# Tail of the last FFN: the last three feature chunks of the second token half are computed token-major, with a reworked weight load, final norm and output scaling

A Trainium2 kernel in Tile, reviewed for correctness before it was run.

## The reference

~~~python
import math
import jax
import jax.numpy as jnp
from jax import lax
import numpy as np
D_MODEL = 1024
BATCH = 1
SEQ = 512
DEPTH = 2
N_MIXERS = 2
N_POOL_LAYERS = (DEPTH + 1) // 2
N_ATTN_LAYERS = DEPTH // 2
POOL_WINDOWS = (2, 4, 8, 16)
N_POOL_GROUPS = len(POOL_WINDOWS)
POOL_GC = D_MODEL // N_POOL_GROUPS
HEAD_DIM = 64
N_HEADS = D_MODEL // HEAD_DIM
N_KV_HEADS = 4
N_GROUPS = N_HEADS // N_KV_HEADS
WINDOW = 128
BLOCK = 128
QKV_DIM = (N_HEADS + 2 * N_KV_HEADS) * HEAD_DIM
D_FF = 2816
CONV_W = 3
RMS_EPS = 1e-6
kernel_name = "hybrid_pool_swa_sink_alibi_convffn"
def rms_norm(x, g):
    xf = x.astype(jnp.float32)
    y = xf * lax.rsqrt(jnp.mean(xf * xf, axis=-1, keepdims=True) + RMS_EPS)
    return (y * g.astype(jnp.float32)).astype(x.dtype)
def alibi_slopes(n_heads):
    h = jnp.arange(1, n_heads + 1, dtype=jnp.float32)
    return jnp.exp2(-8.0 / n_heads * h)
def pool_mixer(h, w, b, scale):
    B, S, D = h.shape
    hf = h.astype(jnp.float32)
    csum = jnp.cumsum(hf, axis=1)
    t1 = jnp.arange(1, S + 1)
    outs = []
    for gi, win in enumerate(POOL_WINDOWS):
        sl = slice(gi * POOL_GC, (gi + 1) * POOL_GC)
        c = csum[..., sl]
        lo = jnp.pad(c, ((0, 0), (win, 0), (0, 0)))[:, :S]
        count = jnp.minimum(t1, win).astype(jnp.float32)
        mean = (c - lo) / count[None, :, None]
        outs.append(mean - hf[..., sl])
    p = jnp.stack(outs, axis=2).astype(h.dtype)
    y = jnp.einsum('bsgc,gcd->bsgd', p, w) + b
    return y.reshape(B, S, D) * scale
def swa_sink_attention(h, w_qkv, b_qkv, sinks, w_o):
    B, S, _ = h.shape
    nb = S // BLOCK
    qkv = h @ w_qkv + b_qkv
    q = qkv[..., :N_HEADS * HEAD_DIM].reshape(B, nb, BLOCK, N_KV_HEADS, N_GROUPS, HEAD_DIM)
    k = qkv[..., N_HEADS * HEAD_DIM:(N_HEADS + N_KV_HEADS) * HEAD_DIM].reshape(B, S, N_KV_HEADS, HEAD_DIM)
    v = qkv[..., (N_HEADS + N_KV_HEADS) * HEAD_DIM:].reshape(B, S, N_KV_HEADS, HEAD_DIM)
    def band(t):
        tp = jnp.pad(t, ((0, 0), (BLOCK, 0), (0, 0), (0, 0)))[:, :S]
        prev = tp.reshape(B, nb, BLOCK, N_KV_HEADS, HEAD_DIM)
        cur = t.reshape(B, nb, BLOCK, N_KV_HEADS, HEAD_DIM)
        return jnp.concatenate([prev, cur], axis=2)
    kb, vb = band(k), band(v)
    scores = jnp.einsum('bnqkgd,bnskd->bnkgqs', q, kb).astype(jnp.float32) * (HEAD_DIM ** -0.5)
    qi = jnp.arange(BLOCK)[:, None]
    kj = jnp.arange(2 * BLOCK)[None, :]
    dist = qi + BLOCK - kj
    key_pos = jnp.arange(nb)[:, None] * BLOCK - BLOCK + jnp.arange(2 * BLOCK)[None, :]
    mask = ((dist >= 0) & (dist < WINDOW))[None] & (key_pos >= 0)[:, None, :]
    slopes = alibi_slopes(N_HEADS).reshape(N_KV_HEADS, N_GROUPS)
    bias = -slopes[:, :, None, None] * dist.astype(jnp.float32)[None, None]
    scores = jnp.where(mask[None, :, None, None], scores + bias, -jnp.inf)
    sink = sinks.astype(jnp.float32).reshape(N_KV_HEADS, N_GROUPS)[None, None, :, :, None, None]
    m = jnp.maximum(jnp.max(scores, axis=-1, keepdims=True), sink)
    p = jnp.exp(scores - m)
    denom = jnp.sum(p, axis=-1, keepdims=True) + jnp.exp(sink - m)
    probs = (p / denom).astype(v.dtype)
    o = jnp.einsum('bnkgqs,bnskd->bnqkgd', probs, vb).reshape(B, S, N_HEADS * HEAD_DIM)
    return o @ w_o
def conv_glu_ffn(h, w_in, conv_w, conv_b, w_out):
    u = h @ w_in
    c = lax.conv_general_dilated(
        u, conv_w[:, None, :].astype(u.dtype), window_strides=(1,),
        padding=[(CONV_W - 1, 0)], dimension_numbers=('NWC', 'WIO', 'NWC'),
        feature_group_count=2 * D_FF) + conv_b
    a, g = c[..., :D_FF], c[..., D_FF:]
    return (a * jax.nn.silu(g)) @ w_out
def setup_inputs(seed: int = 0) -> dict:
    key = jax.random.key(seed)
    ks = jax.random.split(key, 16)
    f32 = jnp.float32
    nrm = lambda k, shape, s: jax.random.normal(k, shape, f32) * s
    return {
        "x": nrm(ks[0], (BATCH, SEQ, D_MODEL), 1.0),
        "pool_w": nrm(ks[1], (N_POOL_LAYERS, N_POOL_GROUPS, POOL_GC, POOL_GC), POOL_GC ** -0.5),
        "pool_b": nrm(ks[2], (N_POOL_LAYERS, N_POOL_GROUPS, POOL_GC), 0.02),
        "pool_scale": 1.0 + nrm(ks[3], (N_POOL_LAYERS, D_MODEL), 0.05),
        "attn_w_qkv": nrm(ks[4], (N_ATTN_LAYERS, D_MODEL, QKV_DIM), D_MODEL ** -0.5),
        "attn_b_qkv": nrm(ks[5], (N_ATTN_LAYERS, QKV_DIM), 0.02),
        "attn_sinks": nrm(ks[6], (N_ATTN_LAYERS, N_HEADS), 0.5),
        "attn_w_o": nrm(ks[7], (N_ATTN_LAYERS, N_HEADS * HEAD_DIM, D_MODEL), (N_HEADS * HEAD_DIM) ** -0.5),
        "norm_mix": 1.0 + nrm(ks[8], (DEPTH, D_MODEL), 0.05),
        "norm_ffn": 1.0 + nrm(ks[9], (DEPTH, D_MODEL), 0.05),
        "ffn_w_in": nrm(ks[10], (DEPTH, D_MODEL, 2 * D_FF), D_MODEL ** -0.5),
        "ffn_conv_w": nrm(ks[11], (DEPTH, CONV_W, 2 * D_FF), CONV_W ** -0.5),
        "ffn_conv_b": nrm(ks[12], (DEPTH, 2 * D_FF), 0.02),
        "ffn_w_out": nrm(ks[13], (DEPTH, D_FF, D_MODEL), D_FF ** -0.5),
        "norm_f": 1.0 + nrm(ks[14], (D_MODEL,), 0.05),
    }
def reference(x, pool_w, pool_b, pool_scale, attn_w_qkv, attn_b_qkv, attn_sinks, attn_w_o,
              norm_mix, norm_ffn, ffn_w_in, ffn_conv_w, ffn_conv_b, ffn_w_out, norm_f):
    h = x
    for i in range(DEPTH):
        hn = rms_norm(h, norm_mix[i])
        j = i // N_MIXERS
        if i % N_MIXERS == 0:
            mix = pool_mixer(hn, pool_w[j], pool_b[j], pool_scale[j])
        else:
            mix = swa_sink_attention(hn, attn_w_qkv[j], attn_b_qkv[j], attn_sinks[j], attn_w_o[j])
        h = h + mix
        hn = rms_norm(h, norm_ffn[i])
        h = h + conv_glu_ffn(hn, ffn_w_in[i], ffn_conv_w[i], ffn_conv_b[i], ffn_w_out[i])
    return rms_norm(h, norm_f)
_drawn_inputs = setup_inputs
def setup_inputs(seed=0):
    import zlib
    import numpy as np
    out = dict(_drawn_inputs(seed))
    spreads = {}
    factors = {'pool_b': 2.841, 'attn_b_qkv': 4.116, 'attn_sinks': 3.635, 'ffn_conv_b': 3.384}
    for name, (base, spread) in spreads.items():
        noise = np.random.default_rng([zlib.crc32(name.encode()), seed]).standard_normal(out[name].shape)
        drawn = base * np.exp(spread * noise) if base else spread * noise
        out[name] = jnp.asarray(drawn.astype(out[name].dtype))
    for name, factor in factors.items():
        out[name] = (out[name] * factor).astype(out[name].dtype)
    return out
~~~

## The kernel before

This version passed the check below.

~~~python
from contextlib import ExitStack
import concourse.bass as bass
import concourse.tile as tile
from concourse import mybir
from concourse._compat import with_exitstack
from concourse.masks import make_identity
F32 = mybir.dt.float32
F32R = mybir.dt.float32r
I32 = mybir.dt.int32
AF = mybir.ActivationFunctionType
ALU = mybir.AluOpType
AX = mybir.AxisListType
P = 128
D = 1024
S = 512
NC = D // P
NT = S // P
WINDOWS = (2, 4, 8, 16)
BW = P + 16
FF = 2816
NF = FF // P
NFH = NF // 2
HD = 64
NH = 16
NKV = 4
EPS = 1e-6
MASKED = -1.0e32
V_PB = 0
V_PS = V_PB + NC
V_NM = V_PS + NC
V_NFF = V_NM + 2 * NC
V_NFIN = V_NFF + 2 * NC
V_BQKV = V_NFIN + NC
V_CW = V_BQKV + 12
V_CB = V_CW + 2 * 3 * 2 * NF
V_BV = V_CB + 2 * 2 * NF
V_SINK = V_BV + 256
NV = V_SINK + NH
@with_exitstack
def trunk(ctx: ExitStack, tc: tile.TileContext, x_tok, x_t, vecs, w_pool, w_kq, w_v, w_o, w_in, w_out, out_a, out_b):
    nc = tc.nc
    V, A, G, T = nc.vector, nc.scalar, nc.gpsimd, nc.tensor
    PSUM = bass.MemoryType.PSUM
    cst = ctx.enter_context(tc.tile_pool(name="cst", bufs=1))
    wp = ctx.enter_context(tc.tile_pool(name="wp", bufs=4))
    xp = ctx.enter_context(tc.tile_pool(name="xp", bufs=NC))
    sm = ctx.enter_context(tc.tile_pool(name="sm", bufs=2))
    def small(pool, n, words, dt=F32, **kw):
        return pool.tile([P, words], dt, **kw)[:, :n]
    pp = ctx.enter_context(tc.tile_pool(name="pp", bufs=1, space=PSUM))
    banks = [pp.tile([P, S], F32, name=f"bank{i}") for i in range(8)]
    rings = {}
    def bank(tag):
        rings[tag].append(rings[tag].pop(0))
        return banks[rings[tag][-1]]
    def mm3(ps, w, x, start, stop, **kw):
        (wh, wl), (xh, xl) = w, x
        T.matmul(ps, lhsT=wh, rhs=xh, start=start, stop=False, **kw)
        T.matmul(ps, lhsT=wh, rhs=xl, start=False, stop=False, **kw)
        T.matmul(ps, lhsT=wl, rhs=xh, start=False, stop=stop, **kw)
    def fetch(src, n, name):
        raw = wp.tile([P, 1024], F32, tag="raw", name=f"{name}_raw", bufs=3)
        nc.sync.dma_start(raw[:, :n], src)
        return raw
    def weights(src, n, name, eng=None, raw=None):
        raw = raw or fetch(src, n, name)
        h = wp.tile([P, 1024], F32R, tag="wh", name=f"{name}_h")
        l = wp.tile([P, 1024], F32R, tag="wl", name=f"{name}_l")
        A.activation(h[:, :n], raw[:, :n], AF.Copy)
        (eng or V).tensor_tensor(l[:, :n], raw[:, :n], h[:, :n].bitcast(F32), ALU.subtract)
        return h, l
    def part(w, k, m=P):
        return tuple(t[:, k * m : (k + 1) * m] for t in w)
    def in_weights(layer, j, s, eng=None, raw=None):
        return weights(w_in[layer, j, s], D, f"wi{layer}_{j}_{s}", eng, raw)
    def out_weights(layer, half, m):
        w = [
            weights(w_out[layer, half, m, :, a * P : b * P], (b - a) * P, f"wo{layer}_{half}_{m}_{a}")
            for a, b in ((0, 6), (6, NFH))
        ]
        return [part(w[k // 6], k % 6) for k in range(NFH)]
    def kept_weights(layer, half, m):
        res = []
        for a in range(0, NFH, 4):
            n = (min(a + 4, NFH) - a) * P
            raw = fetch(w_out[layer, half, m, :, a * P : a * P + n], n, f"wk{m}_{a}")
            h = xp.tile([P, S], F32R, tag="xh", name=f"wk{m}_{a}_h")
            l = xp.tile([P, S], F32R, tag="xl", name=f"wk{m}_{a}_l")
            A.activation(h[:, :n], raw[:, :n], AF.Copy)
            V.tensor_tensor(l[:, :n], raw[:, :n], h[:, :n].bitcast(F32), ALU.subtract)
            res += [part((h, l), k) for k in range(n // P)]
        return res
    eps = small(cst, 1, 32, name="eps")
    V.memset(eps, EPS)
    def load_root(x, name):
        A.activation(small(sm, 1, 32, tag="root", name=name), x, AF.Sqrt)
    load_root(eps, "root0")
    first = tc.tile_pool(name="first", bufs=1)
    fst = first.__enter__()
    xt = fst.tile([P, NT, D], F32, name="xt")
    for i in range(NT):
        nc.sync.dma_start(xt[:, i, :], x_tok[i * P : (i + 1) * P, :])
    vec = small(cst, NV, -(-NV // 64) * 64, name="vec")
    wpool_raw = [fst.tile([P, 1024], F32, name=f"wpool{g}_raw") for g in range(2)]
    for g in range(2):
        nc.sync.dma_start(wpool_raw[g], w_pool[:, g * 1024 : (g + 1) * 1024])
    nc.sync.dma_start(vec, vecs)
    h = [xp.tile([P, S], F32, tag="h", name=f"h{c}") for c in range(NC)]
    def col(i):
        return vec[:, i : i + 1]
    ident = cst.tile([P, P], F32, name="ident")
    make_identity(nc, ident)
    rc = small(fst, 16, 64, name="rc")
    for t in range(15):
        G.memset(rc[:, t : t + 1], 1.0 / (t + 1))
    band = fst.tile([P, 8, BW], F32, name="band")
    for edge in (True, False):
        for g, w in enumerate(WINDOWS):
            b = band[:, 4 * edge + g, :]
            G.memset(b, 1.0 / w)
            G.affine_select(b, b, [[1, BW]], ALU.is_ge, 0.0, base=0, channel_multiplier=-1)
            G.affine_select(b, b, [[-1, BW]], ALU.is_ge, 0.0, base=w - 1, channel_multiplier=1)
            G.affine_select(b, b, [[1, BW]], ALU.not_equal, 1.0 / w - 1.0, base=0, channel_multiplier=-1)
            if edge:
                f = b[:, : w - 1]
                G.affine_select(f, rc[:, : w - 1], [[1, w - 1]], ALU.is_ge, 0.0, base=0, channel_multiplier=-1)
                G.tensor_tensor(f, f, ident[:, : w - 1], ALU.subtract)
    ones = cst.tile([P, P], F32, name="ones")
    G.memset(ones, 1.0)
    def rsqrt_mean(dst, ssq, n, root=False):
        def tmp(k, dt=F32):
            return small(sm, n, 16, dt, tag=f"rs_{k}", name=f"rs_{k}", bufs=4)
        v = tmp("v")
        y = tmp("y")
        if root:
            A.activation(y, ssq, AF.Sqrt, bias=eps, scale=1.0 / D)
            V.tensor_scalar(v, ssq, -0.5 / D, -0.5 * EPS, ALU.mult, ALU.add)
            V.reciprocal(y, y)
        else:
            V.tensor_scalar(v, ssq, 1.0 / D, EPS, ALU.mult, ALU.add)
            sh = tmp("i", I32)
            V.tensor_scalar(sh, v.bitcast(I32), 1, None, ALU.logical_shift_right)
            V.tensor_scalar(y.bitcast(I32), sh, -1.0, float(0x5F3759DF), ALU.mult, ALU.add)
            V.tensor_scalar(v, v, -0.5, None, ALU.mult)
        t = tmp("t")
        steps = 1 if root else 3
        for it in range(steps):
            z = dst if it == steps - 1 else y
            if n == 1:
                V.scalar_tensor_tensor(t, y, y, v, ALU.mult, ALU.mult)
            else:
                V.tensor_tensor(t, y, y, ALU.mult)
                V.tensor_tensor(t, t, v, ALU.mult)
            V.scalar_tensor_tensor(z, t, 1.5, y, ALU.add, ALU.mult)
    class Norm:
        def __init__(self, name):
            self.name = name
            self.acc = None
        def square(self, c, lo, hi):
            sq = sm.tile([P, S], F32, tag="sq", name=f"{self.name}_sq{c}_{lo}")
            A.activation(sq[:, lo:hi], h[c][:, lo:hi], AF.Square)
            return sq
        def add(self, c, lo=0, hi=S, eng=G):
            if self.acc is None:
                self.acc = sm.tile([P, S], F32, tag="sqa", name=f"{self.name}_acc", bufs=1)
                A.activation(self.acc[:, lo:hi], h[c][:, lo:hi], AF.Square)
                return
            sq = self.square(c, lo, hi)
            eng.tensor_tensor(self.acc[:, lo:hi], self.acc[:, lo:hi], sq[:, lo:hi], ALU.add)
        def stats(self, ps, tiles=range(NT)):
            n = len(tiles)
            for i, j in enumerate(tiles):
                T.matmul(ps[:, 2 * i : 2 * i + 2], lhsT=self.acc[:, j * P : (j + 1) * P], rhs=ones[:, :2], start=True, stop=True)
            r = small(sm, NT, 32, tag="r", name=f"{self.name}_r")
            rsqrt_mean(r[:, :n], ps[:, : 2 * n].rearrange("p (a b) -> p a b", b=2)[:, :, 0], n)
            return r
        def spread(self, ps, r, tiles=range(NT)):
            dg = sm.tile([P, S], F32, tag="sq", name=f"{self.name}_d")
            for i, j in enumerate(tiles):
                sl = slice(j * P, (j + 1) * P)
                V.tensor_scalar(dg[:, sl], ident, r[:, i : i + 1], None, ALU.mult)
                T.matmul(ps[:, sl], lhsT=ones, rhs=dg[:, sl], start=True, stop=True)
            rb = sm.tile([P, S], F32, tag="rb", name=f"{self.name}_rb", bufs=1)
            lo, hi = tiles[0] * P, (tiles[-1] + 1) * P
            A.activation(rb[:, lo:hi], ps[:, lo:hi], AF.Copy)
            return rb
    def split_scaled(src, g, name):
        xh = xp.tile([P, S], F32R, tag="xh", name=f"{name}_h")
        xl = xp.tile([P, S], F32R, tag="xl", name=f"{name}_l")
        A.activation(xh, src, AF.Copy, scale=g)
        V.scalar_tensor_tensor(xl, src, g, xh.bitcast(F32), ALU.mult, ALU.subtract)
        return xh, xl
    def pool_mixer(norm, xs, ws):
        r0 = small(fst, NT, 32, name="r0")
        ss0 = small(fst, NT, 32, name="ss0")
        warm = small(fst, BW, 192, name="warm")
        V.memset(warm, 0.0)
        for i in range(12):
            T.matmul(banks[-1][:, :BW], lhsT=warm[:, :P], rhs=warm, start=True, stop=True)
        for i in range(NT):
            junk = fst.tile([P, D], F32, tag="junk", name=f"junk{i}")
            A.activation(junk, xt[:, i, :], AF.Square, accum_out=ss0[:, i : i + 1])
            rsqrt_mean(r0[:, i : i + 1], ss0[:, i : i + 1], 1, root=True)
            V.tensor_scalar(xt[:, i, :], xt[:, i, :], r0[:, i : i + 1], None, ALU.mult)
            n = min(BW, S - i * P)
            for c in range(NC):
                T.matmul(
                    banks[c][:, i * P : i * P + n],
                    lhsT=xt[:, i, c * P : (c + 1) * P],
                    rhs=band[:, (0 if i else 4) + c // 2, :n],
                    start=(i == 0),
                    stop=(i == NT - 1),
                    skip_group_check=True,
                )
        wpool = []
        for g in range(4):
            raw = wpool_raw[g // 2][:, (g % 2) * 512 : (g % 2 + 1) * 512]
            hh = fst.tile([P, 512], F32R, name=f"wpool{g}_h")
            ll = fst.tile([P, 512], F32R, name=f"wpool{g}_l")
            A.activation(hh, raw, AF.Copy)
            G.tensor_tensor(ll, raw, hh.bitcast(F32), ALU.subtract)
            wpool.append((hh, ll))
        pre = [(0, 1), (0, 0), (1, 1), (1, 0)]
        raws = [fetch(w_in[0, j, t], D, f"wi0_{j}_{t}") for j, t in pre[:3]] + [None]
        for c in range(NC):
            nc.sync.dma_start(h[c], x_t[:, c, :])
        pool_x = []
        for c in range(NC):
            pool_x.append(split_scaled(banks[c], col(V_NM + c), f"px{c}"))
            if c % 2:
                ws.append(in_weights(0, *pre[c // 2], G, raws[c // 2]))
        bs = small(cst, NC, 64, name="bs")
        V.tensor_tensor(bs, vec[:, V_PB : V_PB + NC], vec[:, V_PS : V_PS + NC], ALU.mult)
        for c in range(NC):
            A.activation(h[c], h[c], AF.Identity, bias=bs[:, c : c + 1])
            g = c // 2
            ps = bank("ps")
            for k in range(2):
                w = tuple(t[:, k * 256 + (c % 2) * P :][:, :P] for t in wpool[g])
                mm3(ps, w, pool_x[2 * g + k], k == 0, k == 1)
            V.scalar_tensor_tensor(h[c], ps, col(V_PS + c), h[c], ALU.mult, ALU.add)
            xs.append(split_scaled(h[c], col(V_NFF + c), f"f0x{c}"))
            norm.add(c)
    def conv_chunk(fp, layer, ps, rb, m, name):
        u = fp.tile([P, S], F32, tag="u", name=f"{name}_u", bufs=3)
        V.tensor_tensor(u, ps, rb, ALU.mult)
        cw = [col(V_CW + (layer * 3 + t) * 2 * NF + m) for t in range(3)]
        t = fp.tile([P, S], F32, tag="t", name=f"{name}_t", bufs=4)
        A.activation(t, u, AF.Identity, bias=col(V_CB + layer * 2 * NF + m), scale=cw[2])
        V.scalar_tensor_tensor(t[:, 1:], u[:, : S - 1], cw[1], t[:, 1:], ALU.mult, ALU.add)
        V.scalar_tensor_tensor(t[:, 2:], u[:, : S - 2], cw[0], t[:, 2:], ALU.mult, ALU.add)
        return t
    def mlp_in(fp, layer, half, xs, norm, rb, ws0=None):
        todo = [(j, s) for j in range(half * NFH, (half + 1) * NFH) for s in (1, 0)]
        groups = [[t] for t in todo] if rb is not None else [todo[:4]] + [[t] for t in todo[4:]]
        z, conv, pend, r = [], {}, [], None
        for group in groups:
            ws = ws0 or [in_weights(layer, j, s) for j, s in group]
            ws0 = None
            pss = [bank("ps") for j, s in group]
            for k in range(NC):
                for w, ps in zip(ws, pss):
                    mm3(ps, part(w, k), xs[k], k == 0, k == NC - 1)
            pend += zip(group, pss)
            if rb is None:
                if r is None:
                    r = norm.stats(bank("aux"))
                    continue
                rb = norm.spread(bank("aux"), r)
            for (j, s), ps in pend:
                conv[s] = conv_chunk(fp, layer, ps, rb, s * NF + j, f"c{layer}_{j}_{s}")
                if s == 1:
                    A.activation(conv[1], conv[1], AF.Silu)
                    continue
                zz = fp.tile([P, S], F32, tag="zz", name=f"zz{layer}_{j}")
                V.tensor_tensor(zz, conv[0], conv[1], ALU.mult)
                zh = fp.tile([P, S], F32R, tag="zh", name=f"zh{layer}_{j}", bufs=NFH + 2)
                zl = fp.tile([P, S], F32R, tag="zl", name=f"zl{layer}_{j}", bufs=NFH + 2)
                A.activation(zh, zz, AF.Copy)
                V.tensor_tensor(zl, zz, zh.bitcast(F32), ALU.subtract)
                z.append((zh, zl))
            pend = []
        return z, rb
    def mlp_out(layer, half, z, after):
        for m in range(NC):
            w = out_weights(layer, half, m)
            ps = bank("ps")
            for k in range(NFH):
                mm3(ps, w[k], z[k], k == 0, k == NFH - 1)
            V.tensor_tensor(h[m], ps, h[m], ALU.add)
            if after is not None:
                after(m)
    norm0, norm1, norm2, norm3 = (Norm(f"n{i}") for i in range(4))
    xs0, xs1, xs2 = [], [], []
    def after0(m):
        xs1.append(split_scaled(h[m], col(V_NM + NC + m), f"ax{m}"))
        norm1.add(m)
    rings.update(ps=[0, 1, 2, 3, 4, 5], aux=[6, 7])
    ws0 = []
    pool_mixer(norm0, xs0, ws0)
    first.__exit__(None, None, None)
    with tc.tile_pool(name="fp0", bufs=2) as fp:
        z, rb = mlp_in(fp, 0, 0, xs0, norm0, None, ws0)
        mlp_out(0, 0, z, None)
        z, rb = mlp_in(fp, 0, 1, xs0, None, rb)
        mlp_out(0, 1, z, after0)
    rings.update(t=[6, 7], s=[2, 3, 4], pj=[5, 0], av=[1])
    with tc.tile_pool(name="ap", bufs=2) as ap:
        dist = ap.tile([P, 2 * P], F32, name="dist", bufs=1)
        G.iota(dist, [[1, 2 * P]], base=-P, channel_multiplier=-1, allow_small_or_imprecise_dtypes=True)
        G.affine_select(dist, dist, [[-1, 2 * P]], ALU.is_ge, MASKED, base=P, channel_multiplier=1)
        G.affine_select(dist, dist, [[1, 2 * P]], ALU.is_gt, MASKED, base=0, channel_multiplier=-1)
        slopes = [2.0 ** (-8.0 / NH * (i + 1)) for i in range(NH)]
        qs = small(ap, NC, 32, name="qs", bufs=1)
        for i in range(NH):
            G.memset(qs[(i % 2) * HD : (i % 2 + 1) * HD, i // 2 : i // 2 + 1], HD**-0.5 / slopes[i])
        bqs = small(ap, NC, 32, name="bqs", bufs=1)
        V.tensor_tensor(bqs, vec[:, V_BQKV : V_BQKV + 8], qs, ALU.mult)
        vh = ap.tile([P, NT, 9 * HD], F32R, name="vh", bufs=1)
        vl = ap.tile([P, NT, 9 * HD], F32R, name="vl", bufs=1)
        for t in (vh, vl):
            G.memset(t.bitcast(F32), 0.0)
        nsink = small(ap, NH, 64, name="nsink", bufs=1)
        V.tensor_scalar(nsink, vec[:, V_SINK : V_SINK + NH], -1.0, None, ALU.mult)
        def proj(i, ps, ks=range(NC), w=None):
            w = w or weights(w_kq[i], D, f"kq{i}", G if i > 3 else V)
            for k in ks:
                mm3(ps, part(w, k), xs1[k], k == 0, k == NC - 1)
            return w
        kps = [bank("t") for c in range(2)]
        kw = [weights(w_kq[i], D, f"kq{i}") for i in range(2)]
        w0 = weights(w_kq[2], D, "kq2")
        wv = [weights(w_v[:, :1024], 1024, "wv0")]
        for k in range(NC):
            for c in range(2):
                proj(c, kps[c], [k], kw[c])
        r = norm1.stats(bank("av"))
        qps = bank("pj")
        proj(2, qps, w=w0)
        rb = norm1.spread(bank("s"), r)
        wv.append(weights(w_v[:, 1024:], 1024, "wv1"))
        vps = [bank("s") for a in range(2)]
        for j in range(NT):
            for k in range(NC):
                xk = tuple(t[:, j * P : (j + 1) * P] for t in xs1[k])
                wk = part(wv[k // 4], k % 4, 256)
                mm3(vps[j // 2][:, (j % 2) * 256 : (j % 2 + 1) * 256], xk, wk, k == 0, k == NC - 1)
        ku = []
        for c in range(2):
            u = ap.tile([P, S], F32, name=f"ku{c}", bufs=1)
            V.tensor_tensor(u, kps[c], rb, ALU.mult)
            V.tensor_scalar(u, u, col(V_BQKV + 8 + c), None, ALU.add)
            ku.append(u)
        def keys(n):
            src = slice((n % 2) * HD, (n % 2 + 1) * HD)
            dst = slice((1 - n % 2) * HD, (2 - n % 2) * HD)
            u = ku[n // 2]
            kh = ap.tile([P, S], F32R, tag="kh", name=f"kh{n}")
            kl = ap.tile([P, S], F32R, tag="kl", name=f"kl{n}")
            A.activation(kh[src], u[src], AF.Copy)
            V.tensor_tensor(kl[src], u[src], kh[src].bitcast(F32), ALU.subtract)
            A.activation(kh[dst], u[src], AF.Copy)
            V.tensor_copy(kl[dst], kl[src].bitcast(F32))
            return kh, kl
        def queries(c, ps):
            u = sm.tile([P, S], F32, tag="sq", name=f"q{c}_u")
            V.tensor_tensor(u, ps, rb, ALU.mult)
            A.activation(u, u, AF.Identity, scale=qs[:, c : c + 1], bias=bqs[:, c : c + 1])
            res = []
            for par in range(2):
                src = slice(par * HD, (par + 1) * HD)
                dst = slice((1 - par) * HD, (2 - par) * HD)
                t = ap.tile([P, S], F32R, tag="q", name=f"q{c}_{par}", bufs=8)
                A.activation(t[src], u[src], AF.Copy)
                V.tensor_tensor(t[dst], u[src], t[src].bitcast(F32), ALU.subtract)
                res.append(t)
            return res
        key = {0: keys(0)}
        q = {0: queries(0, qps)}
        qps = bank("pj")
        proj(3, qps)
        for j in range(NT):
            ps = vps[j // 2][:, (j % 2) * 256 : (j % 2 + 1) * 256]
            vv = ap.tile([P, 256], F32, tag="vv", name=f"vv{j}", bufs=1)
            V.scalar_tensor_tensor(vv, ps, r[:, j : j + 1], vec[:, V_BV : V_BV + 256], ALU.mult, ALU.add)
            dh, dl = (t[:, j, : 8 * HD].rearrange("p (n z d) -> p n z d", n=4, z=2)[:, :, 1, :] for t in (vh, vl))
            v4 = vv.rearrange("p (n d) -> p n d", n=4)
            A.activation(dh, v4, AF.Copy)
            V.tensor_tensor(dl, v4, dh.bitcast(F32), ALU.subtract)
        q[1] = queries(1, qps)
        oh = ap.tile([P, NC, S], F32R, name="oh", bufs=1)
        ol = ap.tile([P, NC, S], F32R, name="ol", bufs=1)
        wo_w, wo_ps = {}, {}
        def fill_q(c):
            st = {}
            for k in range(NC):
                if k == 0:
                    st["ps"] = bank("pj")
                    st["w"] = None
                st["w"] = proj(2 + c, st["ps"], [k], st["w"])
                if k == NC - 1:
                    q[c] = queries(c, st["ps"])
                yield
        def wo_steps(m, ks):
            for k in ks:
                mm3(wo_ps[m], part(wo_w[m], k), (oh[:, k, :], ol[:, k, :]), k == 0, k == NC - 1)
                yield
        def fill_wo(m, tag, ks):
            if m not in wo_w:
                wo_w[m] = weights(w_o[m], D, f"wo{m}", G if m < 4 else V)
                wo_ps[m] = bank(tag)
            yield from wo_steps(m, ks)
        def work():
            for c in range(2, NC):
                for _ in fill_q(c):
                    yield 0
            for m, ks in ((0, range(4)), (1, range(4)), (0, range(4, 6)), (1, range(4, 6))):
                yield 2 * ks.stop
                for _ in fill_wo(m, "pj", ks):
                    yield 2 * ks.stop
            for m in range(2, 4):
                yield NU
                for _ in fill_wo(m, "s", range(6)):
                    yield NU
        units = [(n, b) for n in range(NKV) for b in range(NT)]
        NU = len(units)
        todo = work()
        need, done = [0], [0]
        def fill(upto, have):
            while done[0] < upto and need[0] <= have:
                need[0] = next(todo, 100)
                done[0] += 1
        def scores(n, b):
            w = P if b == 0 else 2 * P
            neg = small(ap, 4, 32, tag="neg", name=f"neg{n}{b}", bufs=3)
            den = small(ap, 4, 16, tag="den", name=f"den{n}{b}", bufs=3)
            es = small(ap, 4, 16, tag="es", name=f"es{n}{b}", bufs=3)
            sink = nsink[:, 4 * n : 4 * n + 4]
            kk = max(b - 1, 0) * P
            sc = []
            for pr in range(2):
                ps = bank("s")
                st = ap.tile([P, 2, 2 * P], F32, tag="sc", name=f"sc{n}{b}{pr}", bufs=6)
                for par in range(2):
                    o = ps[:, par * 256 : par * 256 + 256]
                    qt = q[2 * n + pr][par][:, b * P : (b + 1) * P]
                    for x, kt in enumerate(key[n]):
                        T.matmul(o, lhsT=qt, rhs=kt[:, kk : kk + 256], start=x == 0, stop=x == 1)
                for par in range(2):
                    i = 2 * pr + par
                    V.tensor_tensor_reduce(
                        out=st[:, par, :w],
                        in0=ps[:, par * 256 : par * 256 + w],
                        in1=dist[:, 2 * P - w :],
                        scale=-slopes[4 * n + i],
                        scalar=sink[:, i : i + 1],
                        op0=ALU.add,
                        op1=ALU.min,
                        accum_out=neg[:, i : i + 1],
                    )
                sc.append(st)
            G.tensor_tensor(es, neg, sink, ALU.subtract)
            heads = [sc[i // 2][:, i % 2, :w] for i in range(4)]
            for i, t in enumerate(heads):
                A.activation(t, t, AF.Exp, bias=neg[:, i : i + 1], scale=-1.0, accum_out=den[:, i : i + 1])
            A.activation(es, es, AF.Exp)
            V.tensor_tensor(den, den, es, ALU.add)
            V.reciprocal(den, den)
            for i, t in enumerate(heads):
                G.tensor_scalar(t, t, den[:, i : i + 1], 1.0, ALU.mult, ALU.mult)
            return sc
        def transposed(n, b, sc):
            pt = []
            for kb in range(1 if b == 0 else 2):
                ps = bank("t")
                for i in range(4):
                    T.transpose(ps[:, i * P : (i + 1) * P], sc[i // 2][:, i % 2, kb * P : (kb + 1) * P], ident)
                th = ap.tile([P, S], F32R, tag="th", name=f"th{n}{b}{kb}")
                tl = ap.tile([P, S], F32R, tag="tl", name=f"tl{n}{b}{kb}")
                A.activation(th, ps, AF.Copy)
                V.tensor_tensor(tl, ps, th.bitcast(F32), ALU.subtract)
                pt.append((th, tl))
            return pt
        def weighted(n, b, pt):
            ps = bank("av")[:, : 2 * P]
            steps = [(kb, par) for kb in range(len(pt)) for par in range(2)]
            for i, (kb, par) in enumerate(steps):
                j = b - len(pt) + 1 + kb
                c0 = (2 * n + 1) * HD - par * HD
                vw = tuple(t[:, j, c0 : c0 + P] for t in (vh, vl))
                px = tuple(t.rearrange("p (a z q) -> p a z q", a=2, z=2)[:, :, par, :] for t in pt[kb])
                mm3(ps, vw, px, i == 0, i == len(steps) - 1)
            p2 = ps.rearrange("p (a q) -> p a q", a=2)
            dh, dl = (t[:, 2 * n : 2 * n + 2, b * P : (b + 1) * P] for t in (oh, ol))
            A.activation(dh, p2, AF.Copy)
            V.tensor_tensor(dl, p2, dh.bitcast(F32), ALU.subtract)
        RATE = 4
        sc, pt = {}, {}
        for i in range(NU + 3):
            base = i * RATE
            have = max(i - 3, 0) if i < NU else NU
            if i < NU:
                n, b = units[i]
                if b == 0:
                    fill(2 * n * NC, 0)
                sc[i] = scores(n, b)
                if b == 2 and n + 1 < NKV:
                    key[n + 1] = keys(n + 1)
            fill(base + 2 * RATE / 3, have)
            if 0 <= i - 3 < NU:
                weighted(*units[i - 3], pt.pop(i - 3))
                have += 1
            if 0 <= i - 2 < NU:
                pt[i - 2] = transposed(*units[i - 2], sc.pop(i - 2))
            fill(base + RATE, have)
        fill(1000, NU)
        for m in range(NC):
            for _ in fill_wo(m, "t", range(6, NC) if m in wo_w else range(NC)):
                pass
            V.tensor_tensor(h[m], wo_ps[m], h[m], ALU.add)
            xs2.append(split_scaled(h[m], col(V_NFF + NC + m), f"f1x{m}"))
            norm2.add(m)
    HS = S // 2
    with tc.tile_pool(name="fp1", bufs=2) as fp:
        rings.update(ps=[5, 0, 1, 2, 3, 4], aux=[6, 7])
        z, rb = mlp_in(fp, 1, 0, xs2, norm2, None)
        mlp_out(1, 0, z, None)
        z, rb = mlp_in(fp, 1, 1, xs2, None, rb)
        rings.update(y=[6, 7], aux=[4, 5])
        tok = [[banks[2 * j + a] for a in range(2)] for j in range(2)]
        hg = [fp.tile([P, S], F32, tag="hg", name=f"hg{m}", bufs=NC) for m in range(NC)]
        def chunk(m, w, lo, hi):
            ps = bank("y")[:, lo:hi]
            for k in range(NFH):
                mm3(ps, w[k], tuple(t[:, lo:hi] for t in z[k]), k == 0, k == NFH - 1)
            V.tensor_tensor(h[m][:, lo:hi], ps, h[m][:, lo:hi], ALU.add)
            if hi == HS or m < NC - 1:
                scale_chunk(m, lo, hi)
        def scale_chunk(m, lo, hi):
            A.activation(hg[m][:, lo:hi], h[m][:, lo:hi], AF.Copy, scale=col(V_NFIN + m))
        def turn(m):
            for j in range(2):
                o = tok[j][m // 4][:, (m % 4) * P : (m % 4 + 1) * P]
                T.transpose(o, hg[m][:, HS + j * P : HS + (j + 1) * P], ident)
        NB = NC - 3
        for m in range(NB):
            chunk(m, out_weights(1, 1, m), 0, S)
            norm3.add(m)
            if m:
                turn(m - 1)
            else:
                load_root(norm3.acc[:, :1], "root1")
        w = {m: (kept_weights if m == NB else out_weights)(1, 1, m) for m in range(NB, NC)}
        for m in range(NB, NC):
            chunk(m, w[m], 0, HS)
            norm3.add(m, 0, HS)
            if m == NB:
                turn(NB - 1)
        for m in range(NB, NC):
            chunk(m, w[m], HS, S)
            if m == NB:
                ra = norm3.stats(bank("aux"), range(2))
            elif m == NB + 1:
                rb = norm3.spread(bank("aux"), ra, range(2))
                turn(NB)
                for c in range(NC):
                    o = fp.tile([P, HS], F32, tag="o", name=f"o{c}", bufs=4)
                    G.tensor_tensor(o, hg[c][:, :HS], rb[:, :HS], ALU.mult)
                    nc.sync.dma_start(out_a[c], o)
            if m < NC - 1:
                norm3.add(m, HS, S, V)
        turn(NC - 2)
        sq = norm3.square(NC - 1, HS, S)
        scale_chunk(NC - 1, HS, S)
        ps = bank("aux")
        for x, t in enumerate((norm3.acc, sq)):
            for j in range(2):
                T.matmul(
                    ps[:, 2 * j : 2 * j + 2],
                    lhsT=t[:, HS + j * P : HS + (j + 1) * P],
                    rhs=ones[:, :2],
                    start=x == 0 and j == 0,
                    stop=x == 1,
                    skip_group_check=True,
                )
        turn(NC - 1)
        r = small(sm, NT, 32, tag="r", name="n3b_r")
        for j in range(2):
            rsqrt_mean(r[:, j : j + 1], ps[:, 2 * j : 2 * j + 1], 1, root=True)
        for j in range(2):
            for a in range(2):
                o = fp.tile([P, S], F32, tag="ob", name=f"ob{j}{a}", bufs=4)
                if a:
                    A.activation(o, tok[j][a], AF.Copy, scale=r[:, j : j + 1])
                else:
                    V.tensor_scalar(o, tok[j][a], r[:, j : j + 1], None, ALU.mult)
                nc.sync.dma_start(out_b[j * P : (j + 1) * P, a * S : (a + 1) * S], o)
def kernel(**inputs):
    import numpy as np
    import concourse.bacc as bacc
    from concourse.bass_utils import run_bass_kernel_spmd
    a = {k: np.asarray(v) for k, v in inputs.items()}
    def cols(v):
        v = v.reshape(-1, v.shape[-1] // P, P)
        return v.transpose(2, 0, 1).reshape(P, -1)
    b_qkv = a["attn_b_qkv"][0]
    vecs = np.concatenate(
        [
            cols(a["pool_b"].reshape(1, D)),
            cols(a["pool_scale"]),
            cols(a["norm_mix"]),
            cols(a["norm_ffn"]),
            cols(a["norm_f"].reshape(1, D)),
            cols(b_qkv.reshape(1, -1)),
            cols(a["ffn_conv_w"].reshape(6, 2 * FF)),
            cols(a["ffn_conv_b"]),
            np.broadcast_to(b_qkv[None, -256:], (P, 256)),
            np.broadcast_to(a["attn_sinks"], (P, NH)),
        ],
        axis=1,
    )
    def tiles(w, k, m):
        n = w.shape[1] // m
        return w.reshape(k, P, n, m).transpose(2, 1, 0, 3).reshape(n, P, k * m)
    x = a["x"][0]
    w_qkv = a["attn_w_qkv"][0]
    kq = tiles(w_qkv[:, :1280], NC, P)
    w_in = np.stack([tiles(w, NC, P).reshape(2, NF, P, D).transpose(1, 0, 2, 3) for w in a["ffn_w_in"]])
    w_out = np.stack([np.stack([tiles(w[i * FF // 2 : (i + 1) * FF // 2], NFH, P) for i in range(2)]) for w in a["ffn_w_out"]])
    arrays = {
        "x_tok": x,
        "x_t": x.reshape(S, NC, P).transpose(2, 1, 0),
        "vecs": vecs,
        "w_pool": a["pool_w"][0].reshape(4, 2, P, 256).transpose(2, 0, 1, 3).reshape(P, 2048),
        "w_kq": np.concatenate([kq[8:], kq[:8]]),
        "w_v": tiles(w_qkv[:, 1280:], NC, 256)[0],
        "w_o": tiles(a["attn_w_o"][0], NC, P),
        "w_in": w_in,
        "w_out": w_out,
    }
    arrays = {k: np.ascontiguousarray(v) for k, v in arrays.items()}
    nc = bacc.Bacc("TRN2", target_bir_lowering=False, num_devices=1)
    args = [nc.dram_tensor(k, v.shape, mybir.dt.from_np(v.dtype), kind="ExternalInput").ap() for k, v in arrays.items()]
    out_a = nc.dram_tensor("out_a", (NC, P, S // 2), F32, kind="ExternalOutput").ap()
    out_b = nc.dram_tensor("out_b", (S // 2, D), F32, kind="ExternalOutput").ap()
    with tile.TileContext(nc) as tc:
        trunk(tc, *args, out_a, out_b)
    r = run_bass_kernel_spmd(nc, [arrays], core_ids=[0])
    a, b = (np.asarray(r.results[0][k]) for k in ("out_a", "out_b"))
    return np.concatenate([a.reshape(D, S // 2).T, b], axis=0).reshape(1, S, D)
~~~

## The change

For tokens 256 to 511, the change computes output features 640 to 1023 of the last FFN directly with tokens on partitions, so these chunks need neither transposes after the projection nor a per-chunk square-and-add. The residual enters PSUM through an identity matmul, and the split `z`·`w` products accumulate onto it, 384 columns per matmul. The sum of squares of the first five chunks is taken early and serves as the bias of the closing square root. One token block's epilogue and stores can then overlap the other block's matmuls.

~~~diff
--- before.py
+++ after.py
@@ -22,8 +22,10 @@
 NFH = NF // 2
 HD = 64
 NH = 16
 NKV = 4
+NB = NC - 3
+LW = (NC - NB) * P
 EPS = 1e-6
 MASKED = -1.0e32
 V_PB = 0
 V_PS = V_PB + NC
@@ -36,9 +38,9 @@
 V_BV = V_CB + 2 * 2 * NF
 V_SINK = V_BV + 256
 NV = V_SINK + NH
 @with_exitstack
-def trunk(ctx: ExitStack, tc: tile.TileContext, x_tok, x_t, vecs, w_pool, w_kq, w_v, w_o, w_in, w_out, out_a, out_b):
+def trunk(ctx: ExitStack, tc: tile.TileContext, x_tok, x_t, vecs, w_pool, w_kq, w_v, w_o, w_in, w_out, w_last, g_last, out_a, out_b):
     nc = tc.nc
     V, A, G, T = nc.vector, nc.scalar, nc.gpsimd, nc.tensor
     PSUM = bass.MemoryType.PSUM
     cst = ctx.enter_context(tc.tile_pool(name="cst", bufs=1))
@@ -78,18 +80,23 @@
             weights(w_out[layer, half, m, :, a * P : b * P], (b - a) * P, f"wo{layer}_{half}_{m}_{a}")
             for a, b in ((0, 6), (6, NFH))
         ]
         return [part(w[k // 6], k % 6) for k in range(NFH)]
-    def kept_weights(layer, half, m):
+    def last_weights():
         res = []
-        for a in range(0, NFH, 4):
-            n = (min(a + 4, NFH) - a) * P
-            raw = fetch(w_out[layer, half, m, :, a * P : a * P + n], n, f"wk{m}_{a}")
-            h = xp.tile([P, S], F32R, tag="xh", name=f"wk{m}_{a}_h")
-            l = xp.tile([P, S], F32R, tag="xl", name=f"wk{m}_{a}_l")
-            A.activation(h[:, :n], raw[:, :n], AF.Copy)
-            V.tensor_tensor(l[:, :n], raw[:, :n], h[:, :n].bitcast(F32), ALU.subtract)
-            res += [part((h, l), k) for k in range(n // P)]
+        for a in range(0, NFH, 2):
+            n = min(2, NFH - a)
+            raw = fetch(w_last[:, a * LW : (a + n) * LW], n * LW, f"wk{a}")
+            if a < NC:
+                pairs = [[xp.tile([P, S], F32R, tag=t, name=f"wk{a + i}_{t}")[:, :LW] for t in ("xh", "xl")] for i in range(n)]
+            else:
+                both = [wp.tile([P, 1024], F32R, tag=t, name=f"wk{a}_{t}") for t in ("wh", "wl")]
+                pairs = [[t[:, i * LW : (i + 1) * LW] for t in both] for i in range(n)]
+            for i, (h, l) in enumerate(pairs):
+                x = raw[:, i * LW : (i + 1) * LW]
+                A.activation(h, x, AF.Copy)
+                V.tensor_tensor(l, x, h.bitcast(F32), ALU.subtract)
+            res += [tuple(p) for p in pairs]
         return res
     eps = small(cst, 1, 32, name="eps")
     V.memset(eps, EPS)
     def load_root(x, name):
@@ -528,74 +535,72 @@
         z, rb = mlp_in(fp, 1, 1, xs2, None, rb)
         rings.update(y=[6, 7], aux=[4, 5])
         tok = [[banks[2 * j + a] for a in range(2)] for j in range(2)]
         hg = [fp.tile([P, S], F32, tag="hg", name=f"hg{m}", bufs=NC) for m in range(NC)]
-        def chunk(m, w, lo, hi):
-            ps = bank("y")[:, lo:hi]
+        gl = fp.tile([P, S], F32, tag="u", name="gl", bufs=3)[:, :LW]
+        nc.sync.dma_start(gl, g_last)
+        def chunk(m, w, hi):
+            ps = bank("y")[:, :hi]
             for k in range(NFH):
-                mm3(ps, w[k], tuple(t[:, lo:hi] for t in z[k]), k == 0, k == NFH - 1)
-            V.tensor_tensor(h[m][:, lo:hi], ps, h[m][:, lo:hi], ALU.add)
-            if hi == HS or m < NC - 1:
-                scale_chunk(m, lo, hi)
-        def scale_chunk(m, lo, hi):
-            A.activation(hg[m][:, lo:hi], h[m][:, lo:hi], AF.Copy, scale=col(V_NFIN + m))
+                mm3(ps, w[k], tuple(t[:, :hi] for t in z[k]), k == 0, k == NFH - 1)
+            V.tensor_tensor(h[m][:, :hi], ps, h[m][:, :hi], ALU.add)
+            A.activation(hg[m][:, :hi], h[m][:, :hi], AF.Copy, scale=col(V_NFIN + m))
+            norm3.add(m, 0, hi)
         def turn(m):
             for j in range(2):
                 o = tok[j][m // 4][:, (m % 4) * P : (m % 4 + 1) * P]
                 T.transpose(o, hg[m][:, HS + j * P : HS + (j + 1) * P], ident)
-        NB = NC - 3
         for m in range(NB):
-            chunk(m, out_weights(1, 1, m), 0, S)
-            norm3.add(m)
+            chunk(m, out_weights(1, 1, m), S)
             if m:
                 turn(m - 1)
             else:
                 load_root(norm3.acc[:, :1], "root1")
-        w = {m: (kept_weights if m == NB else out_weights)(1, 1, m) for m in range(NB, NC)}
+        w = last_weights()
         for m in range(NB, NC):
-            chunk(m, w[m], 0, HS)
-            norm3.add(m, 0, HS)
+            chunk(m, [part(x, m - NB) for x in w], HS)
             if m == NB:
                 turn(NB - 1)
-        for m in range(NB, NC):
-            chunk(m, w[m], HS, S)
-            if m == NB:
-                ra = norm3.stats(bank("aux"), range(2))
-            elif m == NB + 1:
-                rb = norm3.spread(bank("aux"), ra, range(2))
-                turn(NB)
-                for c in range(NC):
-                    o = fp.tile([P, HS], F32, tag="o", name=f"o{c}", bufs=4)
-                    G.tensor_tensor(o, hg[c][:, :HS], rb[:, :HS], ALU.mult)
-                    nc.sync.dma_start(out_a[c], o)
-            if m < NC - 1:
-                norm3.add(m, HS, S, V)
-        turn(NC - 2)
-        sq = norm3.square(NC - 1, HS, S)
-        scale_chunk(NC - 1, HS, S)
-        ps = bank("aux")
-        for x, t in enumerate((norm3.acc, sq)):
-            for j in range(2):
+                ps = bank("aux")
+                for j in range(2):
+                    t = norm3.acc[:, HS + j * P : HS + (j + 1) * P]
+                    T.matmul(ps[:, 2 * j : 2 * j + 2], lhsT=t, rhs=ones[:, :2], start=True, stop=True)
+                ba, bv = (small(sm, 2, 32, tag="nb", name=f"n3b_{x}") for x in "av")
+                p2 = ps[:, :4].rearrange("p (a b) -> p a b", b=2)[:, :, 0]
+                V.tensor_scalar(ba, p2, 1.0 / D, EPS, ALU.mult, ALU.add)
+                V.tensor_scalar(bv, ba, -0.5, None, ALU.mult)
+        last = [tok[j][1][:, S - LW :] for j in range(2)]
+        for j in range(2):
+            sl = slice(HS + j * P, HS + (j + 1) * P)
+            for i in range(NC - NB):
                 T.matmul(
-                    ps[:, 2 * j : 2 * j + 2],
-                    lhsT=t[:, HS + j * P : HS + (j + 1) * P],
-                    rhs=ones[:, :2],
-                    start=x == 0 and j == 0,
-                    stop=x == 1,
-                    skip_group_check=True,
+                    last[j][:, i * P : (i + 1) * P], lhsT=h[NB + i][:, sl], rhs=ident, start=True, stop=False, skip_group_check=True
                 )
-        turn(NC - 1)
-        r = small(sm, NT, 32, tag="r", name="n3b_r")
-        for j in range(2):
-            rsqrt_mean(r[:, j : j + 1], ps[:, 2 * j : 2 * j + 1], 1, root=True)
-        for j in range(2):
-            for a in range(2):
-                o = fp.tile([P, S], F32, tag="ob", name=f"ob{j}{a}", bufs=4)
-                if a:
-                    A.activation(o, tok[j][a], AF.Copy, scale=r[:, j : j + 1])
-                else:
-                    V.tensor_scalar(o, tok[j][a], r[:, j : j + 1], None, ALU.mult)
-                nc.sync.dma_start(out_b[j * P : (j + 1) * P, a * S : (a + 1) * S], o)
+            for k in range(NFH):
+                zk = tuple(t[:, sl] for t in z[k])
+                mm3(last[j], zk, w[k], False, k == NFH - 1, skip_group_check=True)
+                if j == 0 and k == 3:
+                    ra = norm3.stats(bank("aux"), range(2))
+                elif j == 1 and k == 0:
+                    rb = norm3.spread(bank("aux"), ra, range(2))
+                    for c in range(NC):
+                        o = fp.tile([P, HS], F32, tag="o", name=f"o{c}", bufs=4)
+                        G.tensor_tensor(o, hg[c][:, :HS], rb[:, :HS], ALU.mult)
+                        nc.sync.dma_start(out_a[c], o)
+            ss, y, v, t, rj = (small(sm, 1, 16, tag=f"rs_{x}", name=f"n3b{j}_{x}", bufs=4) for x in ("v", "y", "t", "i", "r"))
+            junk = sm.tile([P, S], F32, tag="sq", name=f"n3b{j}_sq")
+            A.activation(junk[:, :LW], last[j], AF.Square, accum_out=ss)
+            A.activation(y, ss, AF.Sqrt, bias=ba[:, j : j + 1], scale=1.0 / D)
+            V.tensor_scalar(v, ss, -0.5 / D, bv[:, j : j + 1], ALU.mult, ALU.add)
+            V.reciprocal(y, y)
+            V.scalar_tensor_tensor(t, y, y, v, ALU.mult, ALU.mult)
+            V.scalar_tensor_tensor(rj, t, 1.5, y, ALU.add, ALU.mult)
+            o = [fp.tile([P, S], F32, tag="ob", name=f"ob{j}{a}", bufs=4) for a in range(2)]
+            A.activation(o[0], tok[j][0], AF.Copy, scale=rj)
+            V.scalar_tensor_tensor(o[1][:, S - LW :], last[j], rj, gl, ALU.mult, ALU.mult)
+            V.tensor_scalar(o[1][:, : S - LW], tok[j][1][:, : S - LW], rj, None, ALU.mult)
+            for a, q in enumerate((nc.sync, nc.scalar)):
+                q.dma_start(out_b[j * P : (j + 1) * P, a * S : (a + 1) * S], o[a])
 def kernel(**inputs):
     import numpy as np
     import concourse.bacc as bacc
     from concourse.bass_utils import run_bass_kernel_spmd
@@ -636,8 +641,10 @@
         "w_v": tiles(w_qkv[:, 1280:], NC, 256)[0],
         "w_o": tiles(a["attn_w_o"][0], NC, P),
         "w_in": w_in,
         "w_out": w_out,
+        "w_last": a["ffn_w_out"][1][FF // 2 :, NB * P :].reshape(NFH, P, LW).transpose(1, 0, 2).reshape(P, NFH * LW),
+        "g_last": np.broadcast_to(a["norm_f"].reshape(1, D)[:, NB * P :], (P, LW)),
     }
     arrays = {k: np.ascontiguousarray(v) for k, v in arrays.items()}
     nc = bacc.Bacc("TRN2", target_bir_lowering=False, num_devices=1)
     args = [nc.dram_tensor(k, v.shape, mybir.dt.from_np(v.dtype), kind="ExternalInput").ap() for k, v in arrays.items()]
~~~

## The check

The check is the build for the chip, then a run in the instruction-level simulator with its race detector on. The run must end, and the outputs must be finite and agree with the reference within bounds. The ways it can end:

A. it passes
B. a data race: two accesses to the same memory (SBUF, PSUM or DRAM) that nothing orders, a PSUM bank conflict among them
C. a semaphore race: a wait that different increments can meet, or an increment or clear that is not ordered with a wait and can change what the wait sees
D. deadlock or hang: instructions wait on each other for ever, whether the build finds the cycle, the simulator stops, or the run times out
E. NaN or inf turns up in an output or on the way
F. wrong values: finite, but they differ from the reference by more than the check allows
G. a read of memory that was never written or still holds another tile's data, or an access out of bounds
H. the build refuses the kernel: no space, an operand or instruction that the hardware rules do not allow, or a check of the builder such as low-precision accumulation
I. the chip stops the program with an error

## The review, before the run

**Least trusted place: the seed of `last[j]`.** `last[j]` is columns 128–511 of `banks[2*j+1]`, so all three slices share one 2 KiB bank on all four quadrants. The loop over `i` issues three matmuls `lhsT=h[NB + i][:, sl], rhs=ident, start=True, stop=False, skip_group_check=True`. After them, `mm3(last[j], zk, w[k], False, ...)` must add onto all 384 columns.

The Trainium skill's PSUM page says a starting matmul clears the written-bits of its whole bank over the quadrants it writes. The data stay, and a later non-starting matmul overwrites wherever the bit is clear. Tracing one bank:
- `i=0` writes columns 128–255 and sets their bits.
- `i=1` clears the bank's bits and sets 256–383.
- `i=2` clears again and sets 384–511.
- The first `wh·xh` product, with start False, overwrites 128–383 and adds only on 384–511. The remaining 32 products add normally.

The residual of chunks 5 and 6 is therefore lost for tokens 256–511; only chunk 7 keeps it. `ss` is then summed from the damaged values, so `rj` is also wrong and mis-scales all 1024 features of those rows. Everything stays finite.

The earlier kernel shows that the simulator clears by bank. Its closing statistics used `start=x == 0 and j == 0` in bank 4. `norm3.stats` had left bits set there on columns 2–3, yet the non-starting `j=1` matmul had to overwrite them. That version passed, so a start at columns 0–1 also clears columns 2–3. `skip_group_check=True` silences the group check. Starting only at `i == 0` would be correct.

**Other PSUM use.**
- `turn(NB - 1)` writes columns 0–127 of banks 1 and 3 before the seeds. Later starts clear bits, not that data.
- The aux ring gives bank 4 to the base statistics, 5 to `stats` and 4 to `spread`. The `ba` read of bank 4 is an ordinary tracked dependency. `bv` depends on `ba`.
- Block 0's epilogue reads banks 0 and 1 while TensorE fills bank 3.

**Slots.**
- `last_weights` takes eight `xh`/`xl` pairs for `a` = 0, 2, 4, 6. Their former holders `xs2` are last read in `mlp_in(fp, 1, 1, ...)`.
- `a` = 8 and 10 take two of four `wh`/`wl` slots, 768 and 384 of 1024 columns.
- `raw` cycles through three slots, each read before reuse. No cyclic wait is found.
- `gl` takes one `u` slot after the convolutions. `ob` has four slots for four tiles, and `nb` two for two.

**Space.** The `sm` pool grows by about 512 bytes per partition. The final phase totals about 209,000 bytes. The attention phase is tightest, about 212,350 against roughly 212,992. It fits by this count, with little margin.

**Layouts.** `w_last` is (128, 11·384), and `part(x, m - NB)` selects the right 128 columns. The argument order matches the dictionary. `g_last` covers features 640–1023, and `o[1][:, :128]` comes from `hg[4]`, already scaled. Both parts of `o[1]` are written before its store.

**Norm arithmetic.** After `chunk(5, HS)`, the second half of `norm3.acc` holds only chunks 0–4, as intended. `v = -0.5/D*ss + bv` equals −½(mean+eps), and the Newton step is right. The first half completes with chunks 6 and 7 before `stats`.

**Unwritten reads and NaN.** All 384 columns are written by the seeds or overwritten by the first product. `ss` is nonnegative and `ba` positive, so the root is safe.

**Semaphores.** None are written by hand; the added buffers have ordinary tile dependencies.

Chances: A 6%, B 1%, C 0.5%, D 1.5%, E 1%, F 85%, G 1%, H 3.5%, I 0.5%.

Forecast: F

## The result

The version gave wrong values.

~~~text
output 0 (1, 512, 1024): relative error 3.622e-01 (under 2e-2 is asked for); farthest at (0, 399, 714): -0.1045018807053566 for -4.314820766448975
~~~

## The repair

A later version passed the same check. Against the failing version:

~~~diff
--- before.py
+++ after.py
@@ -23,8 +23,6 @@
 HD = 64
 NH = 16
 NKV = 4
-NB = NC - 3
-LW = (NC - NB) * P
 EPS = 1e-6
 MASKED = -1.0e32
 V_PB = 0
@@ -39,7 +37,7 @@
 V_SINK = V_BV + 256
 NV = V_SINK + NH
 @with_exitstack
-def trunk(ctx: ExitStack, tc: tile.TileContext, x_tok, x_t, vecs, w_pool, w_kq, w_v, w_o, w_in, w_out, w_last, g_last, out_a, out_b):
+def trunk(ctx: ExitStack, tc: tile.TileContext, x_tok, x_t, vecs, w_pool, w_kq, w_v, w_o, w_in, w_out, out_a, out_b):
     nc = tc.nc
     V, A, G, T = nc.vector, nc.scalar, nc.gpsimd, nc.tensor
     PSUM = bass.MemoryType.PSUM
@@ -81,21 +79,16 @@
             for a, b in ((0, 6), (6, NFH))
         ]
         return [part(w[k // 6], k % 6) for k in range(NFH)]
-    def last_weights():
+    def kept_weights(layer, half, m):
         res = []
-        for a in range(0, NFH, 2):
-            n = min(2, NFH - a)
-            raw = fetch(w_last[:, a * LW : (a + n) * LW], n * LW, f"wk{a}")
-            if a < NC:
-                pairs = [[xp.tile([P, S], F32R, tag=t, name=f"wk{a + i}_{t}")[:, :LW] for t in ("xh", "xl")] for i in range(n)]
-            else:
-                both = [wp.tile([P, 1024], F32R, tag=t, name=f"wk{a}_{t}") for t in ("wh", "wl")]
-                pairs = [[t[:, i * LW : (i + 1) * LW] for t in both] for i in range(n)]
-            for i, (h, l) in enumerate(pairs):
-                x = raw[:, i * LW : (i + 1) * LW]
-                A.activation(h, x, AF.Copy)
-                V.tensor_tensor(l, x, h.bitcast(F32), ALU.subtract)
-            res += [tuple(p) for p in pairs]
+        for a in range(0, NFH, 4):
+            n = (min(a + 4, NFH) - a) * P
+            raw = fetch(w_out[layer, half, m, :, a * P : a * P + n], n, f"wk{m}_{a}")
+            h = xp.tile([P, S], F32R, tag="xh", name=f"wk{m}_{a}_h")
+            l = xp.tile([P, S], F32R, tag="xl", name=f"wk{m}_{a}_l")
+            A.activation(h[:, :n], raw[:, :n], AF.Copy)
+            V.tensor_tensor(l[:, :n], raw[:, :n], h[:, :n].bitcast(F32), ALU.subtract)
+            res += [part((h, l), k) for k in range(n // P)]
         return res
     eps = small(cst, 1, 32, name="eps")
     V.memset(eps, EPS)
@@ -536,70 +529,70 @@
         rings.update(y=[6, 7], aux=[4, 5])
         tok = [[banks[2 * j + a] for a in range(2)] for j in range(2)]
         hg = [fp.tile([P, S], F32, tag="hg", name=f"hg{m}", bufs=NC) for m in range(NC)]
-        gl = fp.tile([P, S], F32, tag="u", name="gl", bufs=3)[:, :LW]
-        nc.sync.dma_start(gl, g_last)
-        def chunk(m, w, hi):
-            ps = bank("y")[:, :hi]
+        def chunk(m, w, lo, hi):
+            ps = bank("y")[:, lo:hi]
             for k in range(NFH):
-                mm3(ps, w[k], tuple(t[:, :hi] for t in z[k]), k == 0, k == NFH - 1)
-            V.tensor_tensor(h[m][:, :hi], ps, h[m][:, :hi], ALU.add)
-            A.activation(hg[m][:, :hi], h[m][:, :hi], AF.Copy, scale=col(V_NFIN + m))
-            norm3.add(m, 0, hi)
+                mm3(ps, w[k], tuple(t[:, lo:hi] for t in z[k]), k == 0, k == NFH - 1)
+            V.tensor_tensor(h[m][:, lo:hi], ps, h[m][:, lo:hi], ALU.add)
+            if hi == HS or m < NC - 1:
+                scale_chunk(m, lo, hi)
+        def scale_chunk(m, lo, hi):
+            A.activation(hg[m][:, lo:hi], h[m][:, lo:hi], AF.Copy, scale=col(V_NFIN + m))
         def turn(m):
             for j in range(2):
                 o = tok[j][m // 4][:, (m % 4) * P : (m % 4 + 1) * P]
                 T.transpose(o, hg[m][:, HS + j * P : HS + (j + 1) * P], ident)
+        NB = NC - 3
         for m in range(NB):
-            chunk(m, out_weights(1, 1, m), S)
+            chunk(m, out_weights(1, 1, m), 0, S)
+            norm3.add(m)
             if m:
                 turn(m - 1)
             else:
                 load_root(norm3.acc[:, :1], "root1")
-        w = last_weights()
+        w = {m: (kept_weights if m == NB else out_weights)(1, 1, m) for m in range(NB, NC)}
         for m in range(NB, NC):
-            chunk(m, [part(x, m - NB) for x in w], HS)
+            chunk(m, w[m], 0, HS)
+            norm3.add(m, 0, HS)
             if m == NB:
                 turn(NB - 1)
-                ps = bank("aux")
-                for j in range(2):
-                    t = norm3.acc[:, HS + j * P : HS + (j + 1) * P]
-                    T.matmul(ps[:, 2 * j : 2 * j + 2], lhsT=t, rhs=ones[:, :2], start=True, stop=True)
-                ba, bv = (small(sm, 2, 32, tag="nb", name=f"n3b_{x}") for x in "av")
-                p2 = ps[:, :4].rearrange("p (a b) -> p a b", b=2)[:, :, 0]
-                V.tensor_scalar(ba, p2, 1.0 / D, EPS, ALU.mult, ALU.add)
-                V.tensor_scalar(bv, ba, -0.5, None, ALU.mult)
-        last = [tok[j][1][:, S - LW :] for j in range(2)]
+        for m in range(NB, NC):
+            chunk(m, w[m], HS, S)
+            if m == NB:
+                ra = norm3.stats(bank("aux"), range(2))
+            elif m == NB + 1:
+                rb = norm3.spread(bank("aux"), ra, range(2))
+                turn(NB)
+                for c in range(NC):
+                    o = fp.tile([P, HS], F32, tag="o", name=f"o{c}", bufs=4)
+                    G.tensor_tensor(o, hg[c][:, :HS], rb[:, :HS], ALU.mult)
+                    nc.sync.dma_start(out_a[c], o)
+            if m < NC - 1:
+                norm3.add(m, HS, S, V)
+        turn(NC - 2)
+        sq = norm3.square(NC - 1, HS, S)
+        scale_chunk(NC - 1, HS, S)
+        ps = bank("aux")
+        for x, t in enumerate((norm3.acc, sq)):
+            for j in range(2):
+                T.matmul(
+                    ps[:, 2 * j : 2 * j + 2],
+                    lhsT=t[:, HS + j * P : HS + (j + 1) * P],
+                    rhs=ones[:, :2],
+                    start=x == 0 and j == 0,
+                    stop=x == 1,
+                    skip_group_check=True,
+                )
+        turn(NC - 1)
+        r = small(sm, NT, 32, tag="r", name="n3b_r")
+        rsqrt_mean(r[:, :2], ps[:, :4].rearrange("p (a b) -> p a b", b=2)[:, :, 0], 2, root=True)
+        o = {(j, a): fp.tile([P, S], F32, tag="ob", name=f"ob{j}{a}", bufs=4) for j in range(2) for a in range(2)}
         for j in range(2):
-            sl = slice(HS + j * P, HS + (j + 1) * P)
-            for i in range(NC - NB):
-                T.matmul(
-                    last[j][:, i * P : (i + 1) * P], lhsT=h[NB + i][:, sl], rhs=ident, start=True, stop=False, skip_group_check=True
-                )
-            for k in range(NFH):
-                zk = tuple(t[:, sl] for t in z[k])
-                mm3(last[j], zk, w[k], False, k == NFH - 1, skip_group_check=True)
-                if j == 0 and k == 3:
-                    ra = norm3.stats(bank("aux"), range(2))
-                elif j == 1 and k == 0:
-                    rb = norm3.spread(bank("aux"), ra, range(2))
-                    for c in range(NC):
-                        o = fp.tile([P, HS], F32, tag="o", name=f"o{c}", bufs=4)
-                        G.tensor_tensor(o, hg[c][:, :HS], rb[:, :HS], ALU.mult)
-                        nc.sync.dma_start(out_a[c], o)
-            ss, y, v, t, rj = (small(sm, 1, 16, tag=f"rs_{x}", name=f"n3b{j}_{x}", bufs=4) for x in ("v", "y", "t", "i", "r"))
-            junk = sm.tile([P, S], F32, tag="sq", name=f"n3b{j}_sq")
-            A.activation(junk[:, :LW], last[j], AF.Square, accum_out=ss)
-            A.activation(y, ss, AF.Sqrt, bias=ba[:, j : j + 1], scale=1.0 / D)
-            V.tensor_scalar(v, ss, -0.5 / D, bv[:, j : j + 1], ALU.mult, ALU.add)
-            V.reciprocal(y, y)
-            V.scalar_tensor_tensor(t, y, y, v, ALU.mult, ALU.mult)
-            V.scalar_tensor_tensor(rj, t, 1.5, y, ALU.add, ALU.mult)
-            o = [fp.tile([P, S], F32, tag="ob", name=f"ob{j}{a}", bufs=4) for a in range(2)]
-            A.activation(o[0], tok[j][0], AF.Copy, scale=rj)
-            V.scalar_tensor_tensor(o[1][:, S - LW :], last[j], rj, gl, ALU.mult, ALU.mult)
-            V.tensor_scalar(o[1][:, : S - LW], tok[j][1][:, : S - LW], rj, None, ALU.mult)
-            for a, q in enumerate((nc.sync, nc.scalar)):
-                q.dma_start(out_b[j * P : (j + 1) * P, a * S : (a + 1) * S], o[a])
+            V.tensor_scalar(o[j, 0], tok[j][0], r[:, j : j + 1], None, ALU.mult)
+            A.activation(o[j, 1], tok[j][1], AF.Copy, scale=r[:, j : j + 1])
+        for j, a in ((0, 0), (0, 1), (1, 0), (1, 1)):
+            q = nc.scalar if (j, a) == (1, 1) else nc.sync
+            q.dma_start(out_b[j * P : (j + 1) * P, a * S : (a + 1) * S], o[j, a])
 def kernel(**inputs):
     import numpy as np
     import concourse.bacc as bacc
@@ -642,8 +635,6 @@
         "w_o": tiles(a["attn_w_o"][0], NC, P),
         "w_in": w_in,
         "w_out": w_out,
-        "w_last": a["ffn_w_out"][1][FF // 2 :, NB * P :].reshape(NFH, P, LW).transpose(1, 0, 2).reshape(P, NFH * LW),
-        "g_last": np.broadcast_to(a["norm_f"].reshape(1, D)[:, NB * P :], (P, LW)),
     }
     arrays = {k: np.ascontiguousarray(v) for k, v in arrays.items()}
     nc = bacc.Bacc("TRN2", target_bir_lowering=False, num_devices=1)
~~~

## Which parts matter

Each of these was run through the same check:

- the repair without its part at lines 26 to 27 (from `NB = NC - 3`) of the failing version: passed the check

## Why

**The fault.** Three residual seeds share one PSUM bank, and each of them opens its own group:

`last = [tok[j][1][:, S - LW :] for j in range(2)]`
`last[j][:, i * P : (i + 1) * P], lhsT=h[NB + i][:, sl], rhs=ident, start=True, stop=False, skip_group_check=True`

`tok[j][1]` is `banks[1]` for `j=0` and `banks[3]` for `j=1`. `S - LW` is 128, so `last[j]` is columns 128–511 of one 2 KiB bank, on all 128 partitions. A starting matmul clears the written-bits of the whole bank over the quadrants it writes and leaves the data in place.

In code order, the events in one bank are:
- `i=0` writes chunk 5 to columns 128–255 and sets their bits.
- `i=1` clears the bank, writes chunk 6 to columns 256–383 and sets those bits.
- `i=2` clears the bank again, writes chunk 7 to columns 384–511 and sets those bits.
- The first product of `mm3(last[j], zk, w[k], False, k == NFH - 1, skip_group_check=True)` spans all 384 columns. It adds on 384–511 and overwrites 128–383, where the bits are clear. The other 32 products then add everywhere.

For tokens 256–511, features 640–895 thus lose `h` and keep only the half-1 projection. `ss` is summed from the damaged bank, so `rj` is wrong for those rows too.

**The message.** Position (399, 714) is the second token block, since 399 − 256 = 143 gives `j=1`. Feature 714 lies in 640–767, which is `i=0`. The value is near zero (-0.1045) where -4.3148 is due, as expected when the residual is missing.

A rough estimate fits as well. Suppose the residual carries nearly all the energy and the reported error is a ratio of norms. Each damaged row then loses a quarter of its energy, and its scale rises by 1/√0.75 = 1.155. The squared error per row is 0.25 + 0.75·0.155² ≈ 0.268. Over half of the rows this gives √0.134 ≈ 0.37, against the reported 3.622e-01.

**The repair.** The passing version removes the token-major path. `chunk(m, w[m], HS, S)` opens each output group once with `k == 0`. The residual is added outside PSUM by `V.tensor_tensor(h[m][:, lo:hi], ps, h[m][:, lo:hi], ALU.add)`. No seed has to survive another start in its bank, so the fault is cured, not hidden.

The constants `NB` and `LW` have nothing to do with it: the repair passed with that part left out. The return to `kept_weights` and the loss of `w_last`, `g_last` and `gl` only follow from the other structure. The new output order and the split of stores between `nc.sync` and `nc.scalar` do not touch the fault.

The smallest repair is `start=i == 0` on the seed matmul (not run). The first seed would clear the bank, and the other two would find clear bits and write their columns. The products would then add on all 384 columns.

**Not settled.** The repair drops the whole path, and no run isolates the seed. A smaller fault elsewhere in the removed code, such as its weights or its epilogue, is not excluded. No per-chunk error was printed, so the survival of chunk 7 rests on the reading alone.

## On a chip

It would do harm on a chip too: the output would be wrong with no error raised. The Trainium skill's page "PSUM — Partial Sum Buffer" reports, measured on trn2, that a second starting matmul in the same bank and quadrant makes the first group's next non-starting matmul overwrite its partial sum. The kernel itself was not run on a chip.

## The review in hindsight

The review was right in letter and, as far as the runs can show, in cause. The deciding step was to place all three slices in one bank and follow the bits: "The first `wh·xh` product, with start False, overwrites 128–383 and adds only on 384–511." It predicted lost residuals in chunks 5 and 6 for tokens 256–511, and the printed position falls in chunk 5 of those tokens.

It backed the rule with the old closing statistics in bank 4. That is evidence for it, because `norm3.stats` had set bits there. `pool_mixer` shows the idiom the seeds needed, `start=(i == 0)`, with later token tiles adding on a 16-column overlap and writing on into the same bank without a start.

One remark went beyond the evidence. That `skip_group_check=True` "silences the group check" is read from the name only.

It predicted no size for the error, though two of eight chunks lost in half of the rows would have given roughly the printed figure.

## What to carry to other kernels

When several matmuls seed different columns of one PSUM bank for a later accumulation, count the starts per bank and quadrant, not per column slice. Only the first matmul issued there may start; the others find clear bits and write. A start clears bits and not data, so the repeated starts in each `vps` bank did no harm: the group in one half is finished before the group in the other half begins. A later start in the same bank and quadrants loses the partial sum of an earlier group that has still to be added to.
